# A change to a kernel

A Trainium2 kernel in raw Bass. Each change is traced through the code before it is run; then its result is given, and at the end why.

## The inputs

From the reference program:

~~~python
D_MODEL = 1024
BATCH = 1
SEQ = 256
DEPTH = 2
HEAD_DIM = 64
N_MIX_HEADS = D_MODEL // HEAD_DIM
CONV_WIDTH = D_MODEL // 4
CONV_GROUPS = CONV_WIDTH // HEAD_DIM
RET_HEADS = (N_MIX_HEADS - CONV_GROUPS) // 2
MOBA_HEADS = N_MIX_HEADS - CONV_GROUPS - RET_HEADS
RET_WIDTH = RET_HEADS * HEAD_DIM
MOBA_WIDTH = MOBA_HEADS * HEAD_DIM
IN_COLS = 4 * RET_WIDTH + 3 * MOBA_WIDTH + 3 * CONV_WIDTH
CONV_K = 3
RET_CHUNK = 128
MOBA_BLOCK = 256
MOBA_TOPK = 3
MOBA_Q_CHUNK = 16
REL_BUCKETS = 32
REL_MAX_DIST = 128
ROPE_BASE = 10000.0
D_FF = 256 * ((8 * D_MODEL // 3 + 255) // 256)
DN_ALPHA = (2.0 * DEPTH) ** 0.25
DN_BETA = (8.0 * DEPTH) ** -0.25
LN_EPS = 1e-5
F32 = jnp.float32
CTX_LEN = 256
GRID_W = 64
N_Q_HEADS = 8
N_KV_HEADS = 2
GQA_GROUP = N_Q_HEADS // N_KV_HEADS
Q_WIDTH = N_Q_HEADS * HEAD_DIM
KV_WIDTH = N_KV_HEADS * HEAD_DIM
CONV_WIDTH_2 = D_MODEL - Q_WIDTH
CONV_KERNEL = 31
IN_COLS_2 = Q_WIDTH + 2 * KV_WIDTH + 2 * CONV_WIDTH_2
Q_BLOCK = 128
def setup_inputs(seed=0):
    out = dict(first_inputs(seed))
    for name, value in second_inputs(seed + 1).items():
        if name != "x":
            out[name + "_2"] = value
    return out
def setup_inputs(seed=0):
    import zlib
    import numpy as np
    out = dict(_drawn_inputs(seed))
    spreads = {}
    factors = {'rel_bias': 3.522,
     'q_gain_2': 8.0,
     'k_gain_2': 8.0,
     'conv_b_2': 3.861,
     'ln_g_2': 4.602,
     'ln_b_2': 5.14,
     'beta_attn_2': 5.265,
     'beta_conv_2': 5.383,
     'final_g_2': 2.825}
    for name, (base, spread) in spreads.items():
        noise = np.random.default_rng([zlib.crc32(name.encode()), seed]).standard_normal(out[name].shape)
        drawn = base * np.exp(spread * noise) if base else spread * noise
        out[name] = __import__('jax').numpy.asarray(drawn.astype(out[name].dtype))
    for name, factor in factors.items():
        out[name] = (out[name] * factor).astype(out[name].dtype)
    return out
~~~

## The kernel

This version passes the check below. Parts that the changes do not touch are left out, as marked.

~~~python
from collections import namedtuple
from contextlib import ExitStack
import concourse.bass as bass
import numpy as np
from concourse import mybir
F32 = mybir.dt.float32
I32 = mybir.dt.int32
U32 = mybir.dt.uint32
ALU = mybir.AluOpType
ACT = mybir.ActivationFunctionType
AX = mybir.AxisListType.X
P = 128
D = 1024
S = 256
TT = S // P
DK = D // P
L = 2
HD = 64
RET_H, MOBA_H = 6, 6
RW, MW, CW1 = 384, 384, 256
QKV1 = 4 * RW + 3 * MW
FF = 2816
FT = FF // P
ALPHA = (2.0 * L) ** 0.25
LN_EPS = 1e-5
REL_BUCKETS, REL_MAX = 32, 128
MASKED = -1.0e30
QH, KVH = 8, 2
QW, KVW = QH * HD, KVH * HD
CW2, TAPS2 = 512, 31
HALO = TAPS2 // 2
QKV2 = QW + 2 * KVW
KV_WORDS = L * (KVH * S + S // P * KVW)
RMS_EPS = 1e-6
EH, EK, TOPK = 8, 128, 16
PICKS = EH * TOPK
WORDS = 6
N_EXP = EK * EK
LOW = -3.0e38
RING = 8
BESIDE = RING + TT
(SLOT_ROWS, SLOT_G, SLOT_PROJ, SLOT_KV, SLOT_W0B, SLOT_W1B, SLOT_W0A, SLOT_W1A,
 SLOT_W2A, SLOT_W2B, SLOT_W3A, SLOT_W3B) = range(12)
SLOT_FROM_TO = [(0, 72), (0, 76), (0, 76), (0, 76), (0, 256), (0, 256), (24, 256), (24, 256), (76, 256), (76, 256), (76, 256), (76, 256)]
SLOTS_OF_CHUNK = [(SLOT_W0A, SLOT_W0B), (SLOT_W1A,), (SLOT_W2A, SLOT_W2B), (SLOT_W3A, SLOT_W3B)]
PLACES = 8
Fetch = namedtuple("Fetch", ["slot", "place", "turn", "follows", "first"])
def ring_plan(n_rows):
    last, of_row, turns, in_place = [-1] * len(SLOT_FROM_TO), [], [0] * PLACES, [-1] * PLACES
    for n in range(n_rows):
        slot = min((i for i, (a, b) in enumerate(SLOT_FROM_TO) if a <= n < b), key=lambda i: (last[i], i))
        place = slot % PLACES
        of_row.append(Fetch(slot, place, turns[place], in_place[place], last[slot] < 0))
        last[slot] = in_place[place] = n
        turns[place] += 1
    return of_row, turns, last
ROW_AT, TURNS_TAKEN, LAST_USE = ring_plan(256)
NSCALE = 4
TAP_HEADS = 12
# ... lines 60 to 65 stand in the diff
WCOL = 4096
MODS_N, MODP, MODW = 6, 4, D // 4
MOD_SETUP, MOD_BESIDE = 2, 6
FRONT, SECOND, LOWER, UPPER, TAIL = range(5)
MOD_HOME = [FRONT, SECOND, SECOND, UPPER, LOWER, LOWER, TAIL, LOWER, UPPER, TAIL, LOWER, UPPER]
PAIRED_ROWS = [(0, 4, TOPK), (4, TOPK, 4)]
PAIRED = sum((a1 - a0) * nb for a0, a1, nb in PAIRED_ROWS)
C_ID, C_FLIP, C_IOTA = 0, P, 2 * P
C_COS1, C_SIN1 = C_IOTA + 16, C_IOTA + 16 + TT * 32
C_COS2, C_SIN2 = C_SIN1 + TT * 32, C_SIN1 + 2 * TT * 32
C_END = C_SIN2 + TT * 32
PER_LAYER = ("inputs_loaded rows_loaded late_rows_loaded stored groups_done dve_step silu_ready gates_loaded stat_ready "
             "root_ready norm_ready xT_ready cols_ready proj_ready conv_in_ready rot_ready qkT_ready max_ready probs_ready "
             "probsT_ready ret_ready conv_ready conv_read pad_ready diag_ready act_in_ready act_out_ready merged_ready "
             "catT_ready mix_read y_scale_ready y_read h_ready picksT_ready keysT_ready score_read up_read conv_done "
             "gelu_done hidden_ready picks_ready rows_used gelu_ready coef_ready weights_spread scaled_rows_used scale_ready "
             "h_copied sums_added down_read").split()
Signals = namedtuple("Signals", ["weights_loaded", *PER_LAYER])
class Groups:
    def __init__(self):
        self.n, self.at = 0, {}
    def mark(self, *name):
        self.n += 1
        self.at[name] = self.n
        return 1
    def of(self, *name):
        return self.at[name]
class Banks:
    def __init__(self, pe, banks):
        self.pe, self.banks, self.i, self.read_out = pe, banks, 0, {}
    def take(self, sem, value):
        b = self.banks[self.i % len(self.banks)]
        self.i += 1
        self.hold(b, sem, value)
        return b
    def in_turn(self):
        n = len(self.banks)
        return [self.banks[(self.i + j) % n] for j in range(n)]
    def leave_out(self, b):
        self.banks, self.i = [x for x in self.in_turn() if x != b], 0
    def put_back(self, b):
        self.banks, self.i = [b] + self.in_turn(), 0
    def hold(self, b, sem, value):
        if b in self.read_out:
            self.pe.wait_ge(*self.read_out[b])
        self.read_out[b] = (sem, value)
class Count:
    def __init__(self):
        self.n, self.reg, self.per = 0, 0, 0
    def next(self, step=1):
        self.n += step
        return self.value()
    def value(self):
        return self.n if self.per == 0 else self.n + self.reg * self.per
# ... lines 120 to 125 left out
def program(nc, A, out):
    with ExitStack() as ctx:
# ... lines 128 to 150 left out
        left_used = sem("left_used")
        beside_used = sem("beside_used")
# ... lines 153 to 160 left out
        layers = [layer_signals(l) for l in range(L)]
# ... lines 162 to 177 left out
        X = sbuf("X", [P, TT, D])
# ... lines 179 to 181 left out
        ROWS = sbuf("ROWS", [P, RING, D])
        H = sbuf("H", [P, TT, D])
# ... lines 184 to 192 left out
        XF = X[:].rearrange("p t d -> p (t d)")
        MODB = XF[0:1, 0:D]
        MODS = XF[:, D:D + 2 * MODW].rearrange("p (i n) -> p i n", i=2)
        COEF = sbuf("COEF", [P, TT, PICKS])
        BASE = sbuf("BASE", [P, 1])
        IDXV = [COEF[:, 1, :].bitcast(I32), sbuf("IDXV", [P, PICKS], I32)[:]]
# ... lines 199 to 219 left out
        def transposes(pe, s, banks, groups, name, src, n_k, sem_, base, width=P):
# ... lines 221 to 277 left out
        def beside_slot(l, n):
            i = (l * 2 * PICKS + n) % BESIDE
            return ROWS[:, i, :] if i < RING else ACC[:, i - RING, :]
# ... lines 281 to 283 left out
        def left_slot(i):
            return i if i < RING else 2 + (i - RING) % (RING - 2)
        def left_in(engine, i):
            slot = left_slot(i)
            beside = (L * 2 * PICKS - LEFT - 1 - slot) // BESIDE + 1
            engine.wait_ge(row_landed[slot], 16 * (beside + (1 if i < RING else 2 + (i - RING) // (RING - 2))))
        def left_fetch(i):
            m = PICKS - LEFT + i
            nc.gpsimd.indirect_dma_start(
                ROWS[:, left_slot(i), :], None, one_by_one, bass.IndirectOffsetOnAxis(IDXV[L - 1][:, m:m + 1], 0),
            ).then_inc(row_landed[left_slot(i)], 16)
# ... lines 295 to 357 left out
        def stream_buffers(ph, latent):
# ... lines 359 to 378 left out
            AR = ROWS[:].rearrange("p k d -> p (k d)")
# ... lines 380 to 427 left out
        def stream_pe_in(pe, s, banks, groups, B, beside=None, first=0, turned=0):
# ... lines 429 to 539 left out
        def peer_pe(pe, s, banks, groups, B, heads, first=0):
            def turn_h(t):
                pe.wait_ge(s.h_ready, t + 1)
                for j in range(2):
                    b = banks.take(s.xT_ready, 4 + t * 2 + j + 1)
                    for k in range(4):
                        o = (4 * j + k) * P
                        ins = nc.tensor.transpose(PS[:, b, k * P:(k + 1) * P], H[:, t, o:o + P], ident)
# ... lines 548 to 580 left out
        def latent_mixer_pe(pe, s, banks, groups, B, first):
# ... lines 582 to 677 left out
            for b in (2, 3):
                groups.at["left", b] = banks.read_out[b]
# ... lines 680 to 707 left out
        def stream_sp(sp, s, groups, B, l, who, beside=None, first=0, left=False, before=None):
# ... lines 709 to 722 left out
            else:
                before()
                gates()
                if left:
                    sp.wait_ge(left_used, LEFT)
                    sp.dma_start(cs_dram[L - 1], H[:, 0, :]).then_inc(s.stored, 16)
# ... lines 729 to 756 left out
        def stream_act_in(act, s, groups, B, nk, beside=None, left=False, turned=0, rooted=0):
# ... lines 758 to 764 left out
            for j in range(8):
# ... lines 766 to 768 left out
                if left and j == 0:
                    act.wait_ge(left_used, 2)
# ... lines 771 to 782 left out
        def context_mixer_act(act, s, groups, B, beside):
# ... lines 784 to 819 left out
            for t in range(TT):
                for c in range(2):
                    b = bank("y", c, t)
                    nc.scalar.activation(H[:, t, c * 512:(c + 1) * 512], PS[:, b, :], ACT.Copy, scale=ri[:, 0, t:t + 1]).then_inc(s.y_read, 1)
# ... lines 824 to 863 left out
        def latent_mixer_act(act, s, groups, B, left):
# ... lines 865 to 910 left out
            if left:
                act.wait_ge(s.stored, 16)
            for c in range(2):
                b = bank("product", "O", 0, c)
                nc.scalar.activation(H[:, 0, c * 512:(c + 1) * 512], PS[:, b, :], ACT.Copy, scale=ri[:, 0, 0:1]).then_inc(s.y_read, 1)
# ... lines 916 to 922 left out
            for b in (2, 3):
                act.wait_ge(*groups.at["left", b])
# ... lines 925 to 927 left out
            for c in range(2):
                b = bank("product", "Y", 1, c)
                nc.scalar.copy(H[:, 1, c * 512:(c + 1) * 512], PS[:, b, :]).then_inc(s.y_read, 1)
# ... lines 931 to 949 left out
        def copy_h(s, t):
            nc.scalar.copy(h_of(t), H[:, t, :]).then_inc(s.h_copied, 1)
        def softmax_act(act, s, B, t, h0, h1, searched):
            act.wait_ge(s.act_in_ready, searched)
            e = B["EI"][:, 2 + t, h0 * TOPK:h1 * TOPK]
            nc.scalar.activation(e, e, ACT.Exp).then_inc(s.act_out_ready, 1)
        def diag(k):
            side = (CT if k < 16 else XT)[:].rearrange("p k s -> p (k s)")
            return side[:, (k % 16) * P:(k % 16 + 1) * P]
        def stream_pool(pool, s, groups, B, left=False):
            if left:
                for i in range(LEFT):
                    if i >= RING:
                        pool.wait_ge(left_used, i - RING + 3)
                    else:
                        last = L * 2 * PICKS - LEFT - 1
                        pool.wait_ge(beside_used, last - (last - left_slot(i)) % BESIDE + 1)
                    left_fetch(i)
            pool.wait_ge(s.cols_ready, 1)
            for k in range(TAPS2):
                if k in (0, 16):
                    pool.wait_ge(s.groups_done, groups.of(*{0: ("xT", TT - 1, 1), 16: ("u", 7)}[k]))
                nc.gpsimd.tensor_scalar(diag(k), ident, B["COLC"][:, 3, k:k + 1], None, ALU.mult).then_inc(s.diag_ready, 1)
        def norm_steps(dve, s, link):
            cur = {"stat": 0}
            def statistic(ins):
                ins.then_inc(s.stat_ready, 1)
                cur["stat"] += 1
            def inverse(i, n):
                dve.wait_ge(s.root_ready, i + 1)
                link(nc.vector.reciprocal(ri[:, i % 2, 0:n], rt[:, i % 2, 0:n]))
                return ri[:, i % 2]
            def inverse_root(n, ins):
                statistic(ins)
                return inverse(cur["stat"] - 1, n)
            def sum_squares(src, width, n=TT):
                i = cur["stat"] % 2
                for t in range(n):
                    ins = nc.vector.tensor_tensor_reduce(PROD[:, 0:width], src(t), src(t), 1.0, 0.0, ALU.mult,
                                                         ALU.add, st[:, i, t:t + 1])
                    if t < n - 1:
                        link(ins)
                return ins
            return statistic, inverse, inverse_root, sum_squares
        def stream_dve_stat(dve, norms, SRC, t):
            statistic, _, _, sum_squares = norms
            statistic(sum_squares(lambda _: SRC[:, t, :], D, 1))
        def stream_dve_norm(dve, s, norms, B, SRC, t):
            r = norms[1](t, 1)
            nc.vector.tensor_scalar(CT_tok(B)[:, t, :], SRC[:, t, :], r[:, 0:1], None, ALU.mult).then_inc(s.norm_ready, 1)
        def stream_dve_cols(dve, s, groups, B):
            dve.wait_ge(s.groups_done, groups.of("cols"))
            b = groups.at["cols", "bank"]
            nc.vector.tensor_copy(B["MODC"][:, 0:8], PS[:, b, 136:144])
            nc.vector.tensor_scalar(B["MODC"][:, 8:16], PS[:, b, 144:152], 1.0, None, ALU.add)
            nc.vector.tensor_copy(B["COLC"][:].rearrange("p j n -> p (j n)"), PS[:, b, 0:136]).then_inc(s.cols_ready, 1)
        def stream_dve_head(dve, s, norms, groups, B, SRC, t):
            stream_dve_stat(dve, norms, SRC, t)
# ... lines 1008 to 1028 stand in the diff
            link(nc.vector.memset(B["PAD"][:, :, HALO + S:S + 2 * HALO], 0.0))
            dve.wait_ge(s.proj_ready, 4)
            q = B["PROJ"][:, :, 0:640].rearrange("p t (h d) -> p t h d", h=10)
            sq = B["QR"][:, :, 0:640].rearrange("p t (h d) -> p t h d", h=10)
            link(nc.vector.tensor_tensor(sq, q, q, ALU.mult))
            r = inverse_root(TT * 10, nc.vector.tensor_reduce(st[:, 0, :].rearrange("p (t h) -> p t h", t=TT), sq, AX, ALU.add))
            link(nc.vector.tensor_tensor(q, q, r[:, 0:TT * 10].rearrange("p (t h o) -> p t h o", t=TT, o=1).to_broadcast([P, TT, 10, HD]), ALU.mult))
            for i, (a, b) in enumerate(((0, 8), (8, 10))):
                gain = GAIN[:, i:i + 1, :].rearrange("p (t h) d -> p t h d", t=1)
                ins = nc.vector.tensor_tensor(q[:, :, a:b, :], q[:, :, a:b, :], gain.to_broadcast([P, TT, b - a, HD]), ALU.mult)
            link(ins)
            kdst = B["QR"][:, :, QW:].rearrange("p t (h c d) -> p t h c d", h=KVH, c=2)
            if latent:
                cos, sin = angles(C_COS2), angles(C_SIN2)
                for a, b in ((0, 8), (8, 10)):
                    src = B["PROJ"][:, :, a * HD:b * HD].rearrange("p t (h d) -> p t h d", h=b - a)
                    q1, q2 = src[:, :, :, 0:32], src[:, :, :, 32:64]
                    n = b - a
                    t1 = B["T1"][:, :, 0:n * 32].rearrange("p t (h d) -> p t h d", h=n)
                    t2 = B["T2"][:, :, 0:n * 32].rearrange("p t (h d) -> p t h d", h=n)
                    cb, sb_ = cos.to_broadcast([P, TT, n, 32]), sin.to_broadcast([P, TT, n, 32])
                    for half, (f1, f2, op) in enumerate(((cb, sb_, ALU.subtract), (sb_, cb, ALU.add))):
                        nc.vector.tensor_tensor(t1, q1, f1, ALU.mult)
                        link(nc.vector.tensor_tensor(t2, q2, f2, ALU.mult))
                        if a == 0:
                            dst = [B["QR"][:, :, 0:QW].rearrange("p t (h d) -> p t h d", h=n)[:, :, :, half * 32:half * 32 + 32]]
                        else:
                            dst = [kdst[:, :, :, c, half * 32:half * 32 + 32] for c in range(2)]
                        for d in dst:
                            ins = nc.vector.tensor_tensor(d, t1, t2, op)
                        link(ins)
            else:
                nc.vector.tensor_copy(B["QR"][:, :, 0:QW], B["PROJ"][:, :, 0:QW])
                for c in range(2):
                    ins = nc.vector.tensor_copy(kdst[:, :, :, c, :], B["PROJ"][:, :, QW:QW + KVW].rearrange("p t (h d) -> p t h d", h=KVH))
                link(ins)
            v0 = TT if latent else 0
            link(nc.vector.tensor_copy(B["V"][:, v0:v0 + TT, :], B["PROJ"][:, :, QW + KVW:QKV2]))
            if latent:
                for h in range(KVH):
                    nc.vector.tensor_copy(B["KT"][:, h, 0:S], B["KTC"][:].rearrange("p l h s -> p (l h) s")[:, bass.ds(l * KVH + h, 1), :].rearrange("p o s -> p (o s)"))
                link(nc.vector.tensor_copy(B["V"][:, 0:TT, :], B["VC"][:].rearrange("p l t n -> p l (t n)")[:, bass.ds(l, 1), :].rearrange("p o n -> p (o n)").rearrange("p (t n) -> p t n", t=TT)))
            dve.sem_inc(s.rot_ready, 1)
            nk = 2 * S if latent else S
            dve.wait_ge(s.conv_in_ready, 8)
            nc.vector.tensor_tensor(B["PAD"][:, :, HALO:HALO + S], B["U"][:, 0:4, :], B["U"][:, 4:8, :], ALU.mult).then_inc(s.pad_ready, 1)
            dve.wait_ge(s.pad_ready, 1)
        def taps_for(s, link, B):
            def tap_step(k):
                for j in range(3):
                    tap = B["COLC"][:, j, k:k + 1]
                    if k == 0:
                        ins = nc.vector.tensor_scalar(B["U"][:, j, :], B["PAD"][:, j, 0:S], tap, B["COLC"][:, j, TAPS2:TAPS2 + 1], ALU.mult, ALU.add)
                    else:
                        ins = nc.vector.scalar_tensor_tensor(B["U"][:, j, :], B["PAD"][:, j, k:k + S], tap, B["U"][:, j, :], ALU.mult, ALU.add)
# ... lines 1084 to 1088 left out
        def context_mixer_dve(dve, s, link, norms, groups, B, SRC):
            statistic, inverse, inverse_root, sum_squares = norms
# ... lines 1091 to 1134 left out
            for t in range(TT):
                dve.wait_ge(s.y_read, 2 * t + 2)
                for c in range(2):
                    dve.wait_ge(s.groups_done, groups.of("mix", c, t))
                    cols = slice(c * 512, (c + 1) * 512)
                    nc.vector.scalar_tensor_tensor(H[:, t, cols], PS[:, groups.at["mix", c, t, "bank"], :], o_scale[:, t:t + 1],
                                                   H[:, t, cols], ALU.mult, ALU.add).then_inc(s.mix_read, 1)
                dve.wait_ge(s.mix_read, 2 * t + 2)
                link(nc.vector.tensor_tensor(H[:, t, :], H[:, t, :], B["ROW"][0], ALU.mult))
                nc.vector.tensor_tensor(SRC[:, t, :], SRC[:, t, :], H[:, t, :], ALU.add).then_inc(s.merged_ready, 1)
                dve.wait_ge(s.merged_ready, 2 + t)
                r = inverse_root(1, sum_squares(lambda _: SRC[:, t, :], D, 1))
                link(nc.vector.scalar_tensor_tensor(H[:, t, :], SRC[:, t, :], r[:, 0:1], B["ROW"][2], ALU.mult, ALU.mult))
                nc.vector.tensor_tensor(H[:, t, :], H[:, t, :], B["ROW"][1], ALU.add).then_inc(s.h_ready, 1)
        def latent_mixer_dve(dve, s, link, norms, groups, B, SRC):
            statistic, inverse, _, _ = norms
# ... lines 1151 to 1176 left out
            def add_product(name, t, c, scale):
# ... lines 1178 to 1180 left out
                nc.vector.scalar_tensor_tensor(H[:, t, cols], PS[:, groups.at["product", name, t, c, "bank"], :], scale,
                                               H[:, t, cols], ALU.mult, ALU.add).then_inc(s.mix_read, 1)
            def onto_x(t):
                nc.vector.tensor_tensor(SRC[:, t, :], SRC[:, t, :], H[:, t, :], ALU.add).then_inc(s.merged_ready, 1)
                dve.wait_ge(s.merged_ready, 2 * t + 2)
            def scaled_h(t, i):
                r = inverse(i, 1)
                link(nc.vector.scalar_tensor_tensor(H[:, t, :], SRC[:, t, :], r[:, 0:1], B["ROW"][2], ALU.mult, ALU.mult))
            def shifted_h(t):
                nc.vector.tensor_tensor(H[:, t, :], H[:, t, :], B["ROW"][1], ALU.add).then_inc(s.h_ready, 1)
# ... lines 1191 to 1212 left out
            link(nc.vector.tensor_tensor(H[:, 0, :], H[:, 0, :], B["ROW"][0], ALU.mult))
            onto_x(0)
            statistic(squares(SRC[:, 0, :], 5, 0))
# ... lines 1216 to 1226 left out
            def second_gate():
                dve.wait_ge(s.mix_read, 4)
                link(nc.vector.scalar_tensor_tensor(H[:, 1, :], H[:, 1, :], ri[:, 0, 1:2], B["ROW"][0], ALU.mult, ALU.mult))
            def second_x():
                onto_x(1)
                statistic(squares(SRC[:, 1, :], 7, 0))
# ... lines 1233 to 1355 left out
        with ExitStack() as ph:
# ... lines 1357 to 1359 left out
            AR = ROWS[:].rearrange("p k d -> p (k d)")
            ACCF, HF = (x[:].rearrange("p t d -> p (t d)") for x in (ACC, H))
# ... lines 1362 to 1489 left out
            def context_sp(sp):
# ... lines 1491 to 1526 left out
                sp.dma_start(X[:], x_dram).then_inc(x_loaded, 16)
# ... lines 1528 to 1566 left out
            def context_dve(dve):
# ... lines 1568 to 1572 left out
                norms = norm_steps(dve, s, link)
                for t in range(TT):
                    stream_dve_stat(dve, norms, CX, t)
                    dve.wait_ge(s.stat_ready, t + 1)
                for t in range(TT):
                    stream_dve_norm(dve, s, norms, BC, CX, t)
                context_dve_cols(dve)
                dve.wait_ge(layers[0].stored, 16)
                stream_dve_in(dve, s, link, norms, groups, BC, CX, 0, False, 0, turned=TT)
                context_mixer_dve(dve, s, link, norms, groups, BC, CX)
# ... lines 1583 to 1593 left out
        with ExitStack() as ph:
# ... lines 1595 to 1640 left out
            def first_pe(pe):
                for l in range(L):
# ... lines 1643 to 1655 left out
                    for i, (c, t) in enumerate(PROJ_ORDER):
                        n = PROJ_CH[c][1]
                        if i in TURNS:
# ... lines 1659 to 1661 left out
                            for j in range(2):
                                b = banks.take(s.xT_ready, u * 2 + j + 1)
                                for k in range(4):
                                    o = (4 * j + k) * P
                                    ins = nc.tensor.transpose(PS[:, b, k * P:(k + 1) * P], X[:, u, o:o + P], ident)
# ... lines 1667 to 1752 left out
                    for t in range(TT):
                        pe.wait_ge(s.h_ready, t + 1)
                        for j in range(2):
                            b = banks.take(s.xT_ready, 4 + t * 2 + j + 1)
                            for k in range(4):
                                o = (4 * j + k) * P
                                ins = nc.tensor.transpose(PS[:, b, k * P:(k + 1) * P], X[:, t, o:o + P], ident)
                            ins.then_inc(s.groups_done, groups.mark("x1T", t, j))
                            groups.at["x1T", t, j, "bank"] = b
                        if t == 1:
                            pe.wait_ge(beside_used, 2 * PICKS * l + EARLY + TURNED + (RET_H + MOBA_H) * PER_HEAD + LATE)
                        for n in range(2):
                            nc.tensor.matmul(PS[:, 4 + 2 * t + n, :], ALPHAI[:], X[:, t, n * 512:(n + 1) * 512], start=True,
# ... lines 1766 to 1795 left out
            def first_sp(sp):
                for l in range(L):
# ... lines 1798 to 1856 left out
                    if l == 0:
                        sp.wait_ge(beside_used, 2 * PICKS)
                        sp.dma_start(cs_dram[l], PROD[:]).then_inc(s.stored, 16)
            def first_act(act):
# ... lines 1861 to 1868 left out
                def h_in_psum(l):
                    if l:
                        act.wait_ge(layers[l - 1].down_read, 2 * TT)
                    nc.scalar.copy(PS[:, 6:8, :].rearrange("p n d -> p (n d)"), H[:, l, :]).then_inc(layers[l].h_copied, 1)
                for l in range(L):
# ... lines 1874 to 1925 left out
                    for i in range(PAIRS):
                        if i == len(DOTS) - 1:
                            act.wait_ge(beside_used, 2 * PICKS * l + PICKS)
# ... lines 1929 to 1937 left out
            def first_dve(dve):
# ... lines 1939 to 1941 left out
                for l in range(L):
# ... lines 1943 to 1949 left out
                    def dots(n, h):
                        for m in range(taken["dots"], taken["dots"] + n):
                            beside_in(dve, l, m)
                            nc.vector.tensor_tensor_reduce(beside_slot(l, m), beside_slot(l, m), h, 1.0, 0.0, ALU.mult, ALU.add,
                                                           DOT[:, 0, m:m + 1]).then_inc(beside_used, 1)
                        taken["dots"] += n
                    def sums(n):
                        for m in range(taken["sums"], taken["sums"] + n):
                            slot, coef, total = beside_slot(l, PICKS + m), COEF[:, 0, m:m + 1], H[:, 0, :] if l else PROD[:]
                            beside_in(dve, l, PICKS + m)
                            if m == 0:
                                nc.vector.tensor_scalar(total, slot, coef, None, ALU.mult).then_inc(beside_used, 1)
                            else:
                                dve.wait_ge(beside_used, 2 * PICKS * l + PICKS + m)
                                nc.vector.scalar_tensor_tensor(total, slot, coef, total, ALU.mult, ALU.add).then_inc(beside_used, 1)
# ... lines 1965 to 2046 left out
                    def norm(t, halves, i, rows):
# ... lines 2048 to 2051 left out
                        dve.wait_ge(s.root_ready, i + 1)
                        link(nc.vector.reciprocal(ri[:, i % 2, 0:1], rt[:, i % 2, 0:1]))
                        for n in range(2):
                            ins = nc.vector.tensor_scalar(X[:, t, n * 512:(n + 1) * 512], halves(n), BN[:, t, 12:13],
                                                          ri[:, i % 2, 0:1], ALU.subtract, ALU.mult)
                        ins.then_inc(s.down_read, 1)
                        dve.wait_ge(s.down_read, i)
                        link(nc.vector.tensor_tensor(X[:, t, :], X[:, t, :], PROJ[:, 0, rows:rows + D], ALU.mult))
                        nc.vector.tensor_tensor(X[:, t, :], X[:, t, :], PROJ[:, 1, rows:rows + D], ALU.add).then_inc(s.h_ready, 1)
                    dve.wait_ge(s.late_rows_loaded, 32)
                    for t in range(TT):
                        for c in range(2):
                            dve.wait_ge(s.groups_done, groups.of("mix", c, t))
                            cols = slice(c * 512, (c + 1) * 512)
                            nc.vector.scalar_tensor_tensor(X[:, t, cols], X[:, t, cols], ALPHA, PS[:, groups.at["mix", c, t, "bank"], :],
                                                           ALU.mult, ALU.add).then_inc(s.mix_read, 1)
                        dve.wait_ge(s.mix_read, 2 * t + 2)
                        norm(t, lambda n: X[:, t, n * 512:(n + 1) * 512], 1 + t, 0)
                    dve.wait_ge(s.catT_ready, 4)
                    nc.vector.memset(APAD[:, :, :, 0:2], 0.0).then_inc(s.conv_done, 1)
                    def rows_beside(i):
                        if i < len(DOTS):
                            dots(DOTS[i], H[:, l, :])
                        else:
                            if i == len(DOTS):
                                dve.wait_ge(s.gelu_ready, 1)
                                link(nc.vector.tensor_tensor(COEF[:, 0, :], DOT[:, 0, :], WGT[:, l, :], ALU.mult))
                            sums(SUMS[l][i - len(DOTS)])
                    rows_beside(0)
                    def hidden(i, r):
                        dve.wait_ge(s.up_read, i + 1)
                        for k in range(3):
                            for j in range(2):
                                c = 2 * i + k * FT + j
                                tap = COLS[:, c:c + 1]
                                if k == 0:
                                    ins = nc.vector.tensor_scalar(HC[:, r, j, :], APAD[:, r, j, 0:S], tap, None, ALU.mult)
                                else:
                                    ins = nc.vector.scalar_tensor_tensor(HC[:, r, j, :], APAD[:, r, j, k:k + S], tap, HC[:, r, j, :], ALU.mult, ALU.add)
                            if k < 2:
                                link(ins)
                        ins.then_inc(s.conv_done, 1)
                        if i < PAIRS - 1:
                            rows_beside(1 + i)
                        dve.wait_ge(s.gelu_done, i + 1)
                        dve.wait_ge(s.groups_done, groups.of("up", i, 1))
                        if i >= 2:
                            dve.wait_ge(s.groups_done, groups.of("down", i - 2))
                        nc.vector.tensor_tensor(HG[r], HC[:, r], PS[:, 2 * r + 1, :].rearrange("p (j s) -> p j s", j=2), ALU.mult
                                                ).then_inc(s.hidden_ready, 1)
                    for i in range(PAIRS):
                        hidden(i, i % 2)
                    sums(BEHIND)
                    dve.wait_ge(s.rows_loaded, 32)
# ... lines 2106 to 2111 stand in the diff
                            dve.wait_ge(cleared, 2)
                            columns(l + 1)
                        if l + 1 == L:
                            latent_dve_head(dve, t)
            def first_pool(pool):
                for l in range(L):
                    fetches = 2 * PICKS - (LEFT if l else 0)
                    for n in range(fetches):
                        if l == 0 and n == 2:
                            pool.wait_ge(raw_loaded, 16 * 2)
                            pool.wait_ge(layers[1].groups_done, of_context.of("mod", L * MODS_N - 1))
                            clear_layer(pool, 0)
                        if l == 0 and n in (0, 2):
                            pool.wait_ge(layers[1].picks_ready, 1 + n // 2)
                        if l == 0 and n == RING:
                            pool.wait_ge(layers[1].groups_done, of_context.of("mod", 9))
                        if n == PICKS + 40:
                            pool.wait_ge(layers[l].groups_done, of_first[l].of("mix", 1, TT - 1))
                            if l:
                                pool.wait_ge(layers[0].stored, 16)
                            clear_layer(pool, 1 - l)
                        if l * 2 * PICKS + n >= BESIDE:
                            pool.wait_ge(beside_used, l * 2 * PICKS + n - BESIDE + 1)
                        index = IDX[:, l, :] if n < PICKS else IDXV[l]
                        nc.gpsimd.indirect_dma_start(
                            beside_slot(l, n), None, one_by_one, bass.IndirectOffsetOnAxis(index[:, n % PICKS:n % PICKS + 1], 0),
                        ).then_inc(row_landed[(l * 2 * PICKS + n) % BESIDE], 16)
        AR = ROWS[:].rearrange("p k d -> p (k d)")
        KX = AR[:, 0:2 * D].rearrange("p (t d) -> p t d", t=TT)
        KS = AR[:, 2 * D:4 * D].rearrange("p (t d) -> p t d", t=TT)
        KGATE = AR[:, 4 * D:5 * D]
        KVS = AR[:, 5 * D:5 * D + TT * 2 * KVW].rearrange("p (t n) -> p t n", t=TT)
        KD = AR[:, 6 * D:6 * D + TT * 2 * KVW].rearrange("p (t h c d) -> p t h c d", t=TT, h=KVH, c=2)
        KW = CT
        def keys_pe_cols(pe, s, banks, groups, B):
            pe.wait_ge(keys_loaded, 16 * 6)
            b = banks.take(s.cols_ready, 2)
            nc.tensor.transpose(PS[:, b, 0:16], MODR, ident[0:16, 0:16]).then_inc(s.groups_done, groups.mark("kcols"))
            groups.at["kcols", "bank"] = b
        def keys_pe_rows(pe, s, banks, groups):
            pe.wait_ge(s.norm_ready, 2 * TT)
            transposes(pe, s, banks, groups, "kxT", lambda t, k: KS[:, t, k * P:(k + 1) * P], DK, s.xT_ready, 8)
        def keys_pe_proj(pe, s, banks, groups):
            pe.wait_ge(s.xT_ready, 12)
            for t in range(TT):
                b = banks.take(s.proj_ready, 4 + t + 1)
                matmul_rows(pe, b, (0, 2 * KVW), lambda k: XT[:, k, t * P:(t + 1) * P], lambda k: KW[:, k, :], DK).then_inc(
                    s.groups_done, groups.mark("kproj", t))
                groups.at["kproj", t, "bank"] = b
        def keys_pe_turn(pe, s, banks, groups):
            pe.wait_ge(s.rot_ready, 2)
            transposes(pe, s, banks, groups, "kT", lambda t, k: KD[:, t, k].rearrange("p c d -> p (c d)"), KVH, s.qkT_ready, 3)
        def keys_sp(sp, s, B):
            sp.wait_ge(s.picks_ready, TT * EH)
# ... lines 2166 to 2228 left out
        with ExitStack() as ph:
# ... lines 2230 to 2232 left out
            of_layer = [Groups() for _ in range(L)]
            def latent_pe(pe):
                for l in range(L):
                    s, groups = layers[l], of_layer[l]
# ... lines 2237 to 2249 left out
                    for n in range(TT * PICKS):
# ... lines 2251 to 2266 left out
                        if l + 1 < L and n == NEXT_COLS:
# ... lines 2268 to 2270 left out
                            stream_pe_cols(pe, layers[l + 1], ahead, of_layer[l + 1], 2 + l)
                        if l + 1 < L and n == NEXT_TURN:
                            stream_pe_turn(pe, layers[l + 1], ahead, of_layer[l + 1], B, 0)
# ... lines 2274 to 2281 left out
            def latent_sp(sp):
                for l in range(L):
                    s, groups = layers[l], of_layer[l]
                    def before():
                        if l == 0:
                            sp.wait_ge(beside_used, L * 2 * PICKS - LEFT)
# ... lines 2288 to 2290 left out
                    stream_sp(sp, s, groups, B, l, 0, first=1, left=l == 0, before=before)
# ... lines 2292 to 2303 left out
                for t in range(TT):
                    sp.wait_ge(final_ready, t + 1)
                    sp.dma_start(out_dram[:, t, :], X[:, t, :]).then_inc(out_stored, 16)
                sp.wait_ge(out_stored, 16 * TT)
            def latent_act_head(act):
                act.wait_ge(cleared, 3)
                stream_act_head(act, layers[0], of_layer[0], B, 0)
            def latent_act(act):
                for l in range(L):
                    s, groups = layers[l], of_layer[l]
                    stream_act_in(act, s, groups, B, 2 * S, left=l == 0, turned=1)
                    later = latent_mixer_act(act, s, groups, B, l == 0)
                    def softmax(k):
                        t, h0, h1 = FOUND[k]
                        softmax_act(act, s, B, t, h0, h1, TT + t * EH + h1)
                    softmax(0)
                    for n in range(TT * PICKS):
                        t, m = divmod(n, PICKS)
                        if n in later:
                            later[n]()
                        if l == 0 and n == KEYS_ROOT7:
                            root(act, s, TT, 8, 1.0 / D, 1)
                        if l == 0 and n == KEYS_ROWS:
                            keys_act_rows(act, s, groups, B)
                        if l == 0 and n == KEYS_PROJ:
                            keys_act_proj(act, s, groups)
                        if l == 0 and n == KEYS_ROOT8:
                            root(act, s, TT * KVH, 9, 1.0 / HD, 1)
                        if l == 0 and n == KEYS_TURN:
                            keys_act_turn(act, s, groups, B)
                        if l + 1 == L and n == FINAL_ROOT:
                            root(act, s, 1, 8, 1.0 / D, 1)
                        if l + 1 < L and n == NEXT_ROOT:
                            act.wait_ge(cleared, 4)
                            root(act, layers[l + 1], 1, 0, 1.0 / D, 1)
                        if l + 1 < L and n == NEXT_COLUMNS:
                            stream_act_turn(act, layers[l + 1], of_layer[l + 1], B, 0)
                        if n in SOFTMAX_AT:
                            softmax(SOFTMAX_AT[n])
                        one = slice(m, m + 1)
                        act.wait_ge(s.rows_used, n + 1)
                        nc.scalar.activation(DOT[:, t, one], DOT[:, t, one], ACT.Gelu).then_inc(s.gelu_ready, 1)
                        act.wait_ge(s.weights_spread, group_of(n) + 1)
                        act.wait_ge(s.gelu_ready, n + 1)
                        nc.scalar.activation(COEF[:, t, one], DOT[:, t, one], ACT.Copy, scale=WGT[:, t, one]).then_inc(s.coef_ready, 1)
                        if n >= NSCALE:
                            act.wait_ge(s.scaled_rows_used, n - NSCALE + 1)
                        act.wait_ge(s.coef_ready, n + 1)
                        nc.scalar.activation(SCALE[:, n % NSCALE, :], ident, ACT.Copy, scale=COEF[:, t, one]).then_inc(s.scale_ready, 1)
                root(act, layers[L - 1], 1, 9, 1.0 / D, 1)
            links, norms = [], []
            def latent_dve_head(dve, t):
                if t == 0:
                    dve.wait_ge(cleared, 3)
                    links.extend(dve_chain(dve, s) for s in layers)
                    norms.extend(norm_steps(dve, s, link) for s, link in zip(layers, links))
                dve.wait_ge(layers[1].h_ready, TT + t + 1)
                stream_dve_head(dve, layers[0], norms[0], of_layer[0], B, X, t)
            def latent_dve(dve):
                def final(t):
                    r = norms[L - 1][1](8 + t, 1)
                    if t == 0:
                        dve.wait_ge(final_loaded, 16)
                    nc.vector.scalar_tensor_tensor(X[:, t, :], X[:, t, :], r[:, 0:1], FG[:], ALU.mult, ALU.mult).then_inc(final_ready, 1)
                for l in range(L):
                    s, groups, link = layers[l], of_layer[l], links[l]
                    statistic, inverse = norms[l][0:2]
                    stream_dve_in(dve, s, link, norms[l], groups, B, X, l, True, 1 + l, left=l == 0, turned=TT - l)
                    within, later = latent_mixer_dve(dve, s, link, norms[l], groups, B, X)
                    search_keys, search_pairs, softmax_tail = search_for(dve, s, link, B, HEADS2, True, TT)
                    def search(head, step):
                        t, h = divmod(head, EH)
                        (search_keys, search_pairs)[step](t, h, h + 1)
                    def onto_stream(t):
                        dve.wait_ge(s.rows_loaded, 16)
                        sums = PS[:, SUMS2[t]:SUMS2[t] + 2, :].rearrange("p n d -> p (n d)")
                        dve.wait_ge(s.scaled_rows_used, (t + 1) * PICKS)
                        link(nc.vector.tensor_tensor(ACC[:, t, :], sums, B["ROW"][2], ALU.mult))
                        nc.vector.tensor_tensor(X[:, t, :], X[:, t, :], ACC[:, t, :], ALU.add).then_inc(s.sums_added, 1)
                        dve.wait_ge(s.sums_added, t + 1)
                    search(0, 0)
                    within["key"]()
                    search(0, 1)
                    for n in range(TT * PICKS):
                        t, m = divmod(n, PICKS)
                        if m == 0:
                            dve.wait_ge(s.h_copied, t + 1)
                        pair_in(dve, l, n)
                        nc.vector.tensor_tensor_reduce(u_of(n), u_of(n), h_of(t), 1.0, 0.0, ALU.mult, ALU.add, DOT[:, t, m:m + 1]
                                                       ).then_inc(s.rows_used, 1)
                        if n in later:
                            later[n]()
                        if n in SPREAD_AT:
                            softmax_tail(*FOUND[SPREAD_AT[n]], SPREAD_AT[n])
                        if n in SEARCH_AT:
                            search(*SEARCH_AT[n])
                        if n == PICKS + 6:
                            onto_stream(0)
                        if l == 0 and n in KEYS_STEP:
                            keys_dve(dve, s, link, groups, B, statistic, inverse, KEYS_STEP[n])
                        if l + 1 == L and n == FINAL_STAT:
                            stream_dve_stat(dve, norms[l], X, 0)
                        if l + 1 == L and n == FINAL_NORM:
                            final(0)
                        if l + 1 < L and n == NEXT_STAT:
                            dve.wait_ge(cleared, 4)
                            stream_dve_stat(dve, norms[l + 1], X, 0)
                        if l + 1 < L and n == NEXT_NORM:
                            stream_dve_norm(dve, layers[l + 1], norms[l + 1], B, X, 0)
                        if l + 1 < L and n == NEXT_READ:
                            stream_dve_cols(dve, layers[l + 1], of_layer[l + 1], B)
                    onto_stream(1)
                    if l + 1 < L:
                        nc.vector.tensor_scalar(BASE[:], BASE[:], float(N_EXP), None, ALU.add)
                stream_dve_stat(dve, norms[L - 1], X, 1)
                final(1)
            def latent_pool(pool):
                for l in range(L):
                    s, groups = layers[l], of_layer[l]
                    stream_pool(pool, s, groups, B, left=l == 0)
# ... lines 2424 to 2540 left out
~~~

## The check

Each version is built for the chip and then run in the instruction-level simulator with its race detector on. The run must end, and the outputs must be finite and agree with the reference within bounds. A version can fail by a data race, a semaphore race, a deadlock, NaN or inf, wrong values, a read of memory that it has not written, or a refusal by the build. The simulator fills memory that was never written with NaN and refuses most reads of bytes that still belong to an earlier tile. The race detector takes semaphore waits and drains, with what follows from them, as order. Queue order serves between TensorE's matmuls and transposes, except in the row-tile case below; on another engine it does not order a compute instruction's write after an earlier compute instruction's read, whatever the distance. It also counts as data races, when nothing orders them, two engines on one PSUM bank and 32-partition quadrant, reads included; two matmuls from different row tiles of one tiling mode into one bank and quadrant; and two Pool instructions in which different Q7 cores both read or both write the same 16 partitions, the cores being counted from each operand's start partition. A wait on an engine's compute instruction covers its earlier compute instructions. Most reads of SBUF or PSUM bytes last written under another tensor's name are refused, padding included.

## Change 1, to the kernel above

~~~diff
--- before.py
+++ after.py
@@ -60,6 +60,7 @@
 def taps_at(i):
     return range(TAPS2 * i // TAP_HEADS, TAPS2 * (i + 1) // TAP_HEADS)
 LEFT = 26
+LEFT_FIRST, LEFT_SECOND = 5, 8
 FOUND = [(0, 0, 1), (0, 1, 2)] + [(t, 2 * q, 2 * q + 2) for t in range(TT) for q in range(4) if t + q]
 UPS = 3
 WS = 4
@@ -1008,21 +1009,25 @@
             if t == 0:
                 stream_dve_cols(dve, s, groups, B)
             stream_dve_norm(dve, s, norms, B, SRC, t)
+        def left_sums(dve, i0, i1):
+            for i in range(i0, i1):
+                m = PICKS - LEFT + i
+                left_in(dve, i)
+                dve.wait_ge(*((left_used, i) if i else (beside_used, L * 2 * PICKS - LEFT)))
+                nc.vector.scalar_tensor_tensor(H[:, 0, :], ROWS[:, left_slot(i), :], COEF[:, 0, m:m + 1], H[:, 0, :], ALU.mult, ALU.add
+                                               ).then_inc(left_used, 1)
         def stream_dve_in(dve, s, link, norms, groups, B, SRC, l, latent, stage, left=False, turned=0):
             statistic, inverse, inverse_root, sum_squares = norms
-            def left_sums():
-                for i in range(LEFT):
-                    m = PICKS - LEFT + i
-                    left_in(dve, i)
-                    if i:
-                        dve.wait_ge(left_used, i)
-                    nc.vector.scalar_tensor_tensor(H[:, 0, :], ROWS[:, left_slot(i), :], COEF[:, 0, m:m + 1], H[:, 0, :], ALU.mult, ALU.add
-                                                   ).then_inc(left_used, 1)
             for t in range(TT):
                 if t >= turned:
-                    stream_dve_head(dve, s, norms, groups, B, SRC, t)
+                    stream_dve_stat(dve, norms, SRC, t)
+                    if t == 0:
+                        stream_dve_cols(dve, s, groups, B)
+                    if left and t == TT - 1:
+                        left_sums(dve, LEFT_FIRST, LEFT_SECOND)
+                    stream_dve_norm(dve, s, norms, B, SRC, t)
             if left:
-                left_sums()
+                left_sums(dve, LEFT_SECOND, LEFT)
             dve.wait_ge(gains_loaded, 16 * 4 * (stage + 1))
             link(nc.vector.tensor_scalar(GAIN[:, 0, :], GAIN[:, 0, :], HD ** -0.5, None, ALU.mult))
             nc.vector.memset(B["PAD"][:, :, 0:HALO], 0.0)
@@ -2106,6 +2111,8 @@
                     for t in range(TT):
                         if t:
                             sums(PICKS - (LEFT if l else 0) - taken["sums"])
+                            if l:
+                                left_sums(dve, 0, LEFT_FIRST)
                         dve.wait_ge(s.groups_done, groups.of(*(("down_first",), ("down", PAIRS - 1))[t]))
                         norm(t, lambda n: PS[:, 4 + 2 * t + n, :], 3 + t, D)
                         if t == 0 and l + 1 < L:
~~~

### Trace

1. Hunks, in order.
   - Constants: `LEFT_FIRST, LEFT_SECOND = 5, 8` is added beside `LEFT = 26`.
   - `stream_dve_in`: the inner `left_sums()` becomes an outer `left_sums(dve, i0, i1)`. Its trip `i = 0` gains a wait on `beside_used`. The call to `stream_dve_head` is expanded in place, with `left_sums(dve, LEFT_FIRST, LEFT_SECOND)` inside `if t >= turned:`. The tail call becomes `left_sums(dve, LEFT_SECOND, LEFT)`. Touched: H[:, 0], ROWS slots, COEF[:, 0], `left_used`, `row_landed`.
   - `first_dve`: for `t = 1` and `l = 1`, `left_sums(dve, 0, LEFT_FIRST)` runs after the last `sums(...)`.

2. Numbers. PICKS = 8 * 16 = 128, and L * 2 * PICKS = 512. RING = 8 and BESIDE = 10. With LEFT = 26, `beside_used` ends at 512 - 26 = 486. The left rows are i = 0..25, with m = 102..127, so COEF[:, 0, m:m+1] stays inside 128 columns. Slots are i for i < 8, then 2 + (i - 8) % 6, giving 2..7 repeatedly.

3. Does the early call in `first_dve` have its rows? The fetches are issued in `stream_pool(..., left=True)`, the first call of `latent_pool`. `first_dve` itself calls `latent_dve_head`, so these functions are stretches of one engine program, and Pool can be in its latent part while DVE is still in its first part. How the functions are chained stands in lines left out.
   For i < 8, Pool waits for `last - (last - left_slot(i)) % BESIDE + 1` with last = 485. For i = 0 this is 485 - 5 + 1 = 481; for i = 4 it is 485 - 1 + 1 = 485; for i = 5 it is 486; for i = 6 it is 485 - 9 + 1 = 477; for i = 7 it is 485 - 8 + 1 = 478. All are at most 486, and `sums(PICKS - LEFT - taken["sums"])` finishes 102 sums before `left_sums` begins. On the printed lines Pool is not blocked by a later DVE step here.

4. Is the accumulator ordered? For l = 1 the sums write `total = H[:, 0, :]`. The new first trip does `dve.wait_ge(beside_used, 486)`, the completion of the last of those sums. Trips i = 1..4 wait `(left_used, i)`, the completion of the preceding left sum. The Trainium skill's VectorE page warns that the drain does not make a same-engine read-after-write safe, so these waits are needed, and they are present. COEF[:, 0, :] was written in `rows_beside` under `link`, before the beside sums that already read it. The question closes with that wait.

5. Are the row waits right? For slot 0, `beside` = (512 - 26 - 1 - 0) // 10 + 1 = 49, and the wait is for 16 * 50. For slot 5 it is 480 // 10 + 1 = 49, again 16 * 50. Each is the full count of one more DMA on that slot, matching the skill's rule that only the full 16 means the data has landed. The index `i` passes through unchanged, so this closes.

6. Can an early `left_used` release a slot too soon? ACT waits `left_used, 2` before its j = 0 work, which says i = 0 and i = 1 have finished. Those are the only left uses of slots 0 and 1. Pool's i = 8 fetch into slot 2 waits 8 - 8 + 3 = 3, the sum of i = 2. i = 9 waits 4 for slot 3, and i = 10 waits 5 for slot 4. The values still mean the same sums, so nothing is released early by meaning.

7. Now the middle piece: which call performs i = 5, 6, 7? It stands under
   `for t in range(TT): if t >= turned: ... if left and t == TT - 1: left_sums(dve, LEFT_FIRST, LEFT_SECOND)`.
   It needs `left` true and also `1 >= turned`. The printed calls are:
   - `context_dve`: `turned=TT`, with `left` at its default False.
   - `latent_dve`: `left=l == 0, turned=TT - l`.
   For l = 0, `left` is True and `turned` = 2 - 0 = 2. Trip t = 0: 0 >= 2 is false. Trip t = 1: 1 >= 2 is false. The body is skipped on both trips.
   For l = 1, `turned` = 1, so t = 1 enters the body, but `left` is False. No printed call reaches the middle piece.

8. Could the head for layer 0 do it elsewhere? `latent_dve_head` is called from `first_dve` for t = 0 and t = 1 and runs `stream_dve_head(...)`. That function holds `stream_dve_stat`, `stream_dve_cols` for t = 0 and `stream_dve_norm`; the diff gives it no `left_sums` call. The statistics for both tiles therefore still happen once, but i = 5..7 happen nowhere.

9. The next DVE lines at l = 0: `if left: left_sums(dve, LEFT_SECOND, LEFT)`, so the first trip is i = 8, slot 2. `left_in(dve, 8)` asks for two left landings on slot 2. Pool's fetch for i = 8 needs `left_used` >= 3, and `left_used` is 5, so it is issued and lands. Then comes `dve.wait_ge(left_used, 8)`. Increments so far: five, from i = 0..4. The only printed incrementer is the instruction inside `left_sums`, and the next one would be issued by DVE after this very wait. DVE stops at 5 < 8.

10. Does any other engine lift it? Pool goes on through i = 10 (wait 5) and stops at i = 11, which waits 11 - 8 + 3 = 6. SP, after `before()` and `gates()`, waits `left_used, LEFT` = 26 before storing H[:, 0]. ACT's later `act.wait_ge(s.stored, 16)` depends on that store. None of these printed steps increments `left_used`.

11. The remaining places. In `stream_dve_in`, the expanded body for l = 1, t = 1 is `stream_dve_stat`, then `stream_dve_norm`, with `stream_dve_cols` skipped since t is not 0; this equals the former `stream_dve_head`. Operands are SBUF float tiles with a [P, 1] scalar, the same instruction as before. No allocation grows.

12. Weighing. The early five sums are ordered by `beside_used` 486, the row landings and `left_used`. The middle three sums sit behind `t >= turned` in a call where `turned` is 2, so they are never emitted, and the wait for 8 cannot be met on any schedule. Skipping them would also give wrong sums, but the run does not get that far. The forecast is a hang, with DVE at `left_used` >= 8 while the semaphore holds 5.

Verdict before the run: it deadlocks (chance of passing: 3 in 100).

### Result

The version deadlocked.

~~~text
DeadlockException: Deadlock detected!
simulate(): machine quiescent with 19 timeline(s) still parked — deadlock:
  core 0 I-14975: parked on SemWait { wait: SyncWait { sync_type: semaphore, id: 141, ant_name: Some("left_used"), wait_mode: sem_ge_imm, wait_value: Some(8), wait_reg: None }, receive_overhead_ns: 7 }
  core 0 I-20495: parked on SemWait { wait: SyncWait { sync_type: semaphore, id: 141, ant_name: Some("left_used"), wait_mode: sem_ge_imm, wait_value: Some(6), wait_reg: None }, receive_overhead_ns: 8 }
  core 0 I-3185: parked on SemWait { wait: SyncWait { sync_type: semaphore, id: 167, ant_name: Some("rot_ready_0"), wait_mode: sem_ge_imm, wait_value: Some(1), wait_reg: None }, receive_overhead_ns: 12 }
  core 0 I-6946: parked on SemWait { wait: SyncWait { sync_type: semaphore, id: 141, ant_name: Some("left_used"), wait_mode: sem_ge_imm, wait_value: Some(26), wait_reg: None }, receive_overhead_ns: 0 }
  core 0 I-7713: parked on SemWait { wait: SyncWait { sync_type: semaphore, id: 160, ant_name: Some("stat_ready_0"), wait_mode: sem_ge_imm, wait_value: Some(3), wait_reg: None }, receive_overhead_ns: 8 }
[cut]
~~~

## Trying a fix

Steps 7 to 9 found this: I-14975 is parked on `left_used` >= 8, the wait of `left_sums(dve, LEFT_SECOND, LEFT)`, at count 5. The waits for 6 and 26 follow from it. Sums 5..7 must be issued where layer 0's second head runs, in `latent_dve_head`.

~~~diff
--- before.py
+++ after.py
@@ -1005,8 +1005,10 @@
             nc.vector.tensor_scalar(B["MODC"][:, 8:16], PS[:, b, 144:152], 1.0, None, ALU.add)
             nc.vector.tensor_copy(B["COLC"][:].rearrange("p j n -> p (j n)"), PS[:, b, 0:136]).then_inc(s.cols_ready, 1)
-        def stream_dve_head(dve, s, norms, groups, B, SRC, t):
+        def stream_dve_head(dve, s, norms, groups, B, SRC, t, left=False):
             stream_dve_stat(dve, norms, SRC, t)
             if t == 0:
                 stream_dve_cols(dve, s, groups, B)
+            if left:
+                left_sums(dve, LEFT_FIRST, LEFT_SECOND)
             stream_dve_norm(dve, s, norms, B, SRC, t)
         def left_sums(dve, i0, i1):
@@ -1021,10 +1023,5 @@
             for t in range(TT):
                 if t >= turned:
-                    stream_dve_stat(dve, norms, SRC, t)
-                    if t == 0:
-                        stream_dve_cols(dve, s, groups, B)
-                    if left and t == TT - 1:
-                        left_sums(dve, LEFT_FIRST, LEFT_SECOND)
-                    stream_dve_norm(dve, s, norms, B, SRC, t)
+                    stream_dve_head(dve, s, norms, groups, B, SRC, t)
             if left:
                 left_sums(dve, LEFT_SECOND, LEFT)
@@ -2366,5 +2363,5 @@
                     norms.extend(norm_steps(dve, s, link) for s, link in zip(layers, links))
                 dve.wait_ge(layers[1].h_ready, TT + t + 1)
-                stream_dve_head(dve, layers[0], norms[0], of_layer[0], B, X, t)
+                stream_dve_head(dve, layers[0], norms[0], of_layer[0], B, X, t, left=t == TT - 1)
             def latent_dve(dve):
                 def final(t):
~~~

The second head now issues sums 5, 6 and 7 between its statistic and its norm, so `left_used` reaches 8 before the tail asks for it. Their fetches wait for `beside_used` of at most 486, already reached, and each sum waits for its predecessor. Slots, coefficients and accumulator are unchanged, and 5 + 3 + 18 makes 26. The remaining risk is a left-out user of `H[:, 0, :]` or slots 5 to 7 that the earlier sums now meet. Chance of passing: 90 in 100.

The patched version passed the check.

The pass confirms that sums 5 to 7 now run in layer 0's second head and that the count reaches 8 and then 26; it settles nothing for a chip, where the patched version was not run. The patch cures the fault and keeps all three parts of the split. It gives up only the expanded head in `stream_dve_in`. Starting the tail at `LEFT_FIRST` would also close the count, but would lose the middle part.

## Why change 1 failed

The rule comes from the code: a wait for at least a count needs that many increments that do not themselves stand behind the wait. Before the change one loop over `range(LEFT)` protected these lines, since every trip but the first waited for the trip just before it in the same loop. A chip would hang too; the Trainium skill's page on debugging hangs names unsatisfiable semaphore waits as a cause.

The trace in hindsight. The forecast was right, and by the true cause. Step 7 decided it by putting the arguments of each printed call into the guards, and steps 9 and 10 carried it to the parked waits; these steps hold. Step 3 left the chaining of functions to lines left out. The failing run's parked waits settle that the five early sums ran and that Pool had reached its left fetches. The patched version's pass bears out steps 3 to 6: with the middle sums issued, the row waits, the accumulator's order and the slot releases raised no fault in the simulator.

To carry over. When a run of semaphore-chained steps is split among several call sites, evaluate each site's guards with the arguments of its actual calls and check that the index ranges emitted join without a gap.
